# Two-layer hybrid block with latent attention, gated recurrence and retention

A Trainium2 kernel in Tile, and a series of changes to it. Each change is traced through the code, then its result is given.

The kernel runs two layers over 512 tokens held as four 128-token tiles, with a latent-attention branch, a gated recurrence branch and a retention branch, and writes the last 256 tokens. Calls on the `Engine` objects are recorded with the buffers they read and write, then put in an order and emitted to the five engines. Matrix products through `mm3` split each operand into a `F32R` hi part and its remainder and accumulate three matmuls into an `mm` bank; VectorE, ScalarE and GpSimd handle statistics, gates and softmax. Working tiles rotate through tags such as `t2`, `sm` and `st`, constants have a tag of their own, and the framework's dependency tracking supplies every semaphore.

## The inputs

The reference program's inputs, by name, type and shape:

~~~text
x: float32 [1, 256, 1024]
c: float32 [1, 1024]
ctx: float32 [1, 256, 1024]
c_ctx: float32 [1024]
w_mod: float32 [2, 1024, 3072]
b_mod: float32 [2, 3072]
norm_gain: float32 [2, 1024]
w_in: float32 [2, 1024, 10944]
conv_w: float32 [2, 4, 1024]
conv_b: float32 [2, 1024]
lru_wa: float32 [2, 2, 8, 128, 128]
lru_ba: float32 [2, 2, 1024]
lru_wx: float32 [2, 2, 8, 128, 128]
lru_bx: float32 [2, 2, 1024]
lru_lambda: float32 [2, 2, 1024]
ret_theta: float32 [2, 2, 4]
ret_gain: float32 [2, 1024]
mla_q_norm: float32 [2, 384]
mla_w_q_up: float32 [2, 384, 1536]
mla_kv_norm: float32 [2, 256]
mla_w_kv_up: float32 [2, 256, 2048]
mla_g_qn: float32 [2, 128]
mla_g_qr: float32 [2, 64]
mla_g_kn: float32 [2, 128]
mla_g_kr: float32 [2, 64]
w_down_a: float32 [2, 1024, 1024]
w_down_b: float32 [2, 1024, 1024]
w_down_c: float32 [2, 1024, 1024]
w_out: float32 [2, 1024, 1024]
~~~

## The kernel

This version passes the check below. Parts that the changes do not touch are left out, as marked.

~~~python
from contextlib import ExitStack
import heapq
import numpy as np
import concourse.bass as bass
import concourse.tile as tile
from concourse import mybir
from concourse._compat import with_exitstack
from concourse.masks import make_identity
F32 = mybir.dt.float32
F32R = mybir.dt.float32r
AF = mybir.ActivationFunctionType
ALU = mybir.AluOpType
AX = mybir.AxisListType
PSUM = bass.MemoryType.PSUM
D = 1024
DEPTH = 2
NK = D // 128
TOK = 512
NTT = TOK // 128
EPS = 1e-6
SCALE = (128 + 64) ** -0.5
LN16 = 2.772588722239781
NT2 = 21
NSM = 6
NMM = 8
LRU_GROUPS = (tuple((i,) for i in range(8)), ((0, 1), (2, 3), (4, 5), (6, 7)))
MERGE_C = (1.3, 1.2)
MERGE_A = 1.2
RET_RATE = 1.1
UP_RATE = (1.8, 1.8)
HF_ACT = (3, 4)
SELF = {"PE": 0.0, "DVE": 127.0, "ACT": 142.0, "POOL": 130.0}
LATENCY = (650.0, 300.0, 200.0)
SWITCH = 600
WINDOW = {"t2": 12, "sm": 24, "st": 24, "mm": 32}
FIRST = {"mm": 4}
RESERVE = {"t2": 3, "sm": 1, "st": 4, "mm": 1}
NRAW = 5
NHI = 5
NLO = 5
UNIT_KINDS = ["xa", "ga", "q", "k", "v", "gb", "gc", "gma", "gmb", "gmc", "da", "db", "dc", "wo"]
UNIT = {kind: 8 * i for i, kind in enumerate(UNIT_KINDS)}
COLS = {}
# ... lines 44 to 47 left out
NCOL = _n
class View:
    def __init__(self, buf, idx, chain):
        self.buf, self.idx, self.chain = buf, idx, chain
    @property
    def shape(self):
        return (128,) + self.idx.shape
    def _with(self, idx, step):
        return View(self.buf, idx, self.chain + (step,))
    def __getitem__(self, key):
        key = key if isinstance(key, tuple) else (key,)
        return self._with(self.idx[key[1:]], ("get", key))
    def rearrange(self, pattern, **sizes):
        return self._with(_rearrange(self.idx, pattern, sizes), ("rearrange", pattern, sizes))
    def unsqueeze(self, d):
        return self._with(np.expand_dims(self.idx, d - 1), ("unsqueeze", d))
    def to_broadcast(self, shape):
        return self._with(np.broadcast_to(self.idx, tuple(shape[1:])), ("to_broadcast", list(shape)))
    def bitcast(self, dt):
        return self._with(self.idx, ("bitcast", dt))
    def real(self):
        ap = self.buf.tile()
        for step in self.chain:
            if step[0] == "get":
                ap = ap[step[1]]
            elif step[0] == "rearrange":
                ap = ap.rearrange(step[1], **step[2])
            else:
                ap = getattr(ap, step[0])(step[1])
        return ap
# ... lines 78 to 105 left out
class Buf:
    def __init__(self, pool, tag, shape, dtype, psum):
        self.pool, self.tag, self.shape, self.dtype, self.psum = pool, tag, list(shape), dtype, psum
        self.handle = None
        self.writes, self.reads = [], []
        self.users = 0
        self.seq = None
        self.live = False
        self.groups = []
    def tile(self):
        if self.handle is None:
            self.handle = self.pool.tile(self.shape, self.dtype, tag=self.tag, name=self.tag)
        return self.handle
    def view(self):
        n = int(np.prod(self.shape[1:]))
        return View(self, np.arange(n).reshape(self.shape[1:]), ())
# ... lines 122 to 124 left out
    def __init__(self, nc):
        self.nc = nc
        self.ops = []
        self.tags = {}
    def pool(self, pool, tag, bufs, psum=False):
        self.tags[tag] = {"bufs": bufs, "pool": pool, "psum": psum, "queue": []}
    def tile(self, tag, shape, dtype):
        t = self.tags[tag]
        b = Buf(t["pool"], tag, shape, dtype, t["psum"])
        return b.view()
# ... lines 135 to 210 left out
        def push(op):
            heapq.heappush(wait[op.engine], (op.ready, op.prio, n, id(op), op))
# ... lines 213 to 217 left out
        def switch(op):
            return op.table is not None and op.table != table[0]
# ... lines 220 to 316 left out
    def stuck(self, nxt, free, wait, avail):
        msg = [f"free {free}"]
        for e, a in avail.items():
            for pr, _, op in sorted(a)[:3]:
                msg.append(f"{e} {op.method} {pr} {[(b.tag, b.seq, nxt[b.tag]) for b in op.allocs]}")
        raise RuntimeError("\n".join(msg))
    def emit(self, order):
        eng = {"PE": self.nc.tensor, "DVE": self.nc.vector, "ACT": self.nc.scalar, "POOL": self.nc.gpsimd, "SP": self.nc.sync}
        def r(x):
            return x.real() if isinstance(x, View) else x
        for op in order:
            getattr(eng[op.engine], op.method)(*[r(x) for x in op.args], **{k: r(v) for k, v in op.kwargs.items()})
_MASKS = {}
# ... lines 330 to 343 left out
    def __init__(self, rec, name):
        self.rec, self.name = rec, name
    def __getattr__(self, method):
        def call(*args, **kwargs):
            views = [x for x in list(args) + list(kwargs.values()) if isinstance(x, View)]
            outs = [x for x in (args[0], kwargs.get("accum_out")) if isinstance(x, View)]
            ins = [v for v in views if all(v is not o for o in outs)]
            cost, lag = _cost(self.name, method, args, kwargs)
            return self.rec.add(self.name, method, args, kwargs, outs, ins, cost, lag)
        return call
def _latency(a, b):
    return LATENCY[0] if b == "PE" else LATENCY[1] if a == "PE" else LATENCY[2]
def _size(v):
    return v.idx.size
# ... lines 358 to 391 left out
def tile_hybrid(ctx, tc, ins, out):
    nc = tc.nc
    rec = Recorder(nc)
    T, V, A, G, S = (Engine(rec, e) for e in ("PE", "DVE", "ACT", "POOL", "SP"))
    def pool(name, bufs, tags=None, psum=False):
        p = ctx.enter_context(tc.tile_pool(name=name, bufs=bufs, **({"space": PSUM} if psum else {})))
        for tag in tags or [name]:
            rec.pool(p, tag, bufs, psum)
        return p
# ... lines 401 to 412 left out
    def ctile(shape, dt=F32, name=None):
        rec.pool(const, name, 1)
        return rec.tile(name, shape, dt)
    def big(dt=F32R):
        return rec.tile("t2", [128, 1024], dt)
    def small(dt=F32, n=512):
        return rec.tile("sm", [128, n], dt)
    def stat(n=1):
        return rec.tile("st", [128, 16], F32)[:, 0:n]
    def bank():
        return rec.tile("mm", [128, 512], F32)
    class Slab:
        def __init__(self, dt=F32R):
            self.dt, self.t, self.at = dt, None, 1024
        def take(self, n):
            if self.at + n > 1024:
                self.t, self.at = big(self.dt), 0
            self.at += n
            return self.t[:, self.at - n:self.at]
        def pair(self, n):
            if self.at + 2 * n > 1024:
                self.t, self.at = big(self.dt), 0
            return self.take(n), self.take(n)
    def f(ap):
        return ap.bitcast(F32)
    def split(hi, lo, src):
        A.copy(hi, src)
        V.tensor_tensor(lo, src, f(hi), op=ALU.subtract)
    def split_scaled(hi, lo, src, g):
        A.activation(hi, src, AF.Copy, scale=g)
        V.scalar_tensor_tensor(lo, src, g, f(hi), op0=ALU.mult, op1=ALU.subtract)
    def scale_rows(dst, src, r):
        if src.buf.psum:
            A.activation(dst, src, AF.Copy, scale=r)
        else:
            V.tensor_scalar(dst, src, r, None, op0=ALU.mult)
    def mm3(ps, terms, start=True, stop=True):
        n = len(terms)
        for i, (lh, ll, rh, rl) in enumerate(terms):
            T.matmul(ps, lh, rh, start=start and i == 0, stop=False)
            T.matmul(ps, lh, rl, start=False, stop=False)
            T.matmul(ps, ll, rh, start=False, stop=stop and i == n - 1)
    def load_raw(src, n=1024):
        raw = rec.tile("raw", [128, 1024], F32)
        S.dma_start(raw[:, 0:n], src)
        return raw[:, 0:n]
    def load(src, n=1024):
        return split_raw(load_raw(src, n), n)
    def split_raw(raw, n):
        hi = rec.tile("whi", [128, 1024], F32R)[:, 0:n]
        lo = rec.tile("wlo", [128, 1024], F32R)[:, 0:n]
        split(hi, lo, raw)
        return hi, lo
    def unit(l, kind, j):
        return load(ins["wu"][l, UNIT[kind] + j])
    ident = ctile([128, 128], name="ident")
    make_identity(nc, ident.buf.tile())
    nhalf = ctile([128, 8], F32, name="nhalf")
    V.memset(nhalf, -0.5)
    ones = ctile([128, 128], F32R, name="ones")
    V.tensor_scalar(ones, ident, 0.0, 1.0, op0=ALU.mult, op1=ALU.add)
    def cload(name, shape):
        t = ctile(shape, F32, name=name)
        S.dma_start(t, ins[name])
        return t
    cvec = cload("cvec", [128, 2, 8])
    sel = cload("sel", [128, 2])
    cols = cload("cols", [128, DEPTH, NCOL])
    def transpose(dst, src):
        T.transpose(dst, src, ident)
    def power(ss):
        G.tensor_tensor(ss, ss, nhalf[:, 0:ss.shape[-1]], op=ALU.pow)
    def rstd(ss, n):
        V.tensor_scalar(ss, ss, 1.0 / n, EPS, op0=ALU.mult, op1=ALU.add)
        power(ss)
    cf = ctile([128, 2, 8], F32, name="cf")
    cz = ctile([128, 8, 32], F32, name="cz")
    G.memset(cz, 0.0)
    A.activation(cf, cvec, AF.Tanh, scale=0.5)
    V.scalar_tensor_tensor(cf, cf, 1.0, cvec, op0=ALU.add, op1=ALU.mult)
    V.tensor_scalar(cf, cf, 0.5, None, op0=ALU.mult)
    V.tensor_copy(cz[:, :, 0:2].rearrange("p k v -> p v k"), cf)
    def col(l, name, j=0, n=1):
        c = COLS[name] + j
        return cols[:, l, c:c + n]
    def put_columns(l, c, src, gt, sh):
        s = slice(2 * c, 2 * c + 2)
        V.tensor_copy(sh[:, s, :], src[:, 0:2, :])
        ng = col(l, "ng", s.start, 2).unsqueeze(2).to_broadcast([128, 2, 2])
        V.scalar_tensor_tensor(gt[:, s, :], src[:, 2:4, :], 1.0, ng, op0=ALU.add, op1=ALU.mult)
    def mod_pe(l, c, wm, gt, sh):
        ps = bank()
        for kp in range(4):
            raw = wm[c][kp]
            for kk in range(2):
                k = 2 * kp + kk
                q = 32 * (k % 4)
                T.matmul(ps[q:q + 32, :], cz[:, k, :], raw[:, kk * 512:(kk + 1) * 512], start=k < 4, stop=k >= 4)
        m5 = small()
        A.copy(m5, ps)
        pc = bank()
        for ct in range(4):
            T.matmul(pc[:, 2 * ct:2 * ct + 2], m5[:, ct * 128:(ct + 1) * 128], sel, start=True, stop=True)
        t = stat(8).rearrange("p (c v) -> p c v", v=2)
        bc = col(l, "bm", 4 * c, 4).unsqueeze(2).to_broadcast([128, 4, 2])
        V.tensor_tensor(t, pc[:, 0:8].rearrange("p (c v) -> p c v", v=2), bc, op=ALU.add)
        put_columns(l, c, t, gt, sh)
    def mod_acc(l, c, nv, acc):
        for kp in range(4):
            raw = load_raw(ins["wmod"][l, 4 * c + kp])
            for kk in range(2):
                k = 2 * kp + kk
                w = raw[:, kk * 512:(kk + 1) * 512]
                for v in range(nv):
                    d = acc[:, v * 512:(v + 1) * 512]
                    if k == 0:
                        V.tensor_scalar(d, w, cf[:, v, k:k + 1], None, op0=ALU.mult)
                    else:
                        V.scalar_tensor_tensor(d, w, cf[:, v, k:k + 1], d, op0=ALU.mult, op1=ALU.add)
            yield
    def mod_dve(l, gt, sh):
        for c in range(4):
            acc = big(F32)
            yield from mod_acc(l, c, 2, acc)
            t = stat(8).rearrange("p (c v) -> p c v", v=2)
            for v in range(2):
                pt = bank()
                for ct in range(4):
                    transpose(pt[:, ct * 128:(ct + 1) * 128], acc[:, v * 512 + ct * 128:v * 512 + (ct + 1) * 128])
                V.tensor_reduce(t[:, :, v], pt.rearrange("p (c t) -> p c t", c=4), axis=AX.X, op=ALU.add)
            bc = col(l, "bm", 4 * c, 4).unsqueeze(2).to_broadcast([128, 4, 2])
            V.tensor_tensor(t, t, bc, op=ALU.add)
            put_columns(l, c, t, gt, sh)
            yield
    def mod_gates(l, gates):
        nv = len(gates)
        for c in range(2):
            acc = big(F32)
            yield from mod_acc(l, 4 + c, nv, acc)
            hi, lo = big(), big()
            split(hi[:, 0:nv * 512], lo[:, 0:nv * 512], acc[:, 0:nv * 512])
            bg = small()
            S.dma_start(bg, ins["bgate"][l, :, c * 512:(c + 1) * 512])
            for v in range(nv):
                ps = bank()
                s = slice(v * 512, (v + 1) * 512)
                T.matmul(ps, ones, hi[:, s], start=True, stop=False)
                T.matmul(ps, ones, lo[:, s], start=False, stop=True)
                V.tensor_tensor(gates[v][:, c * 512:(c + 1) * 512], ps, bg, op=ALU.add)
            yield
    layer = [0]
    def norm_begin(x):
        xn = big(F32)
        ss = stat()
        A.activation(xn, x, AF.Square, accum_out=ss)
        rstd(ss, D)
        V.tensor_scalar(xn, x, ss, None, op0=ALU.mult)
        return xn
# ... lines 571 to 587 left out
    def norm_channels(xn, kt, gt, sh, hh, hl):
        pt = bank()
        for tt in range(NTT):
            transpose(pt[:, tt * 128:(tt + 1) * 128], xn[tt][:, kt * 128:(kt + 1) * 128])
        hf = small()
        A.activation(hf[:, 0:256], pt[:, 0:256], AF.Identity, scale=gt[:, kt, 1:2], bias=sh[:, kt, 1:2])
        V.tensor_scalar(hf[:, 256:512], pt[:, 256:512], gt[:, kt, 0:1], sh[:, kt, 0:1], op0=ALU.mult, op1=ALU.add)
        split(hh[:, kt, :], hl[:, kt, :], hf)
# ... lines 596 to 614 left out
    def silu_gate(l, kind, j):
        ps = proj(bank(), l, kind, j, l == 1)
        t = small()[:, 0:ps.shape[1]]
        A.activation(t, ps, AF.Tanh, scale=0.5)
        V.scalar_tensor_tensor(t, t, 1.0, ps, op0=ALU.add, op1=ALU.mult)
        return t
    def rope_load(l):
        t = small()
        S.dma_start(t[:, 0:384], ins["mrope"])
        S.dma_start(t[:, 384:512], ins["grope"][l])
        return t
    def rope_tables(l, t=None):
        tabs = []
        t = t or rope_load(l)
        mrope = t[:, 0:384].rearrange("p (a s d) -> p a s d", a=2, s=3)
        grope = t[:, 384:512].rearrange("p (a d) -> p a d", a=2)
        for i in range(2):
            for j in range(2):
                t = rec.tile(f"rt{i}{j}", [128, 3, 64], F32)
                V.tensor_tensor(t, mrope[:, j], grope[:, i:i + 1, :].to_broadcast([128, 3, 64]), op=ALU.mult)
                tabs.append(t)
        return tabs
    def rope_tok(dst, src, r, nh, tt, ct, sn):
        i = 0 if tt < 2 else tt - 1
        x = small().rearrange("p (i h d) -> p i h d", i=4, h=2)
        V.tensor_tensor(x[:, 0, 0:nh], src, r.unsqueeze(2).to_broadcast([128, nh, 64]), op=ALU.mult)
        V.tensor_tensor(x[:, 1, 0:nh], x[:, 0, 0:nh], ct[:, i:i + 1, :].to_broadcast([128, nh, 64]), op=ALU.mult)
        V.tensor_tensor(x[:, 2, 0:nh], x[:, 0, 0:nh], sn[:, i:i + 1, :].to_broadcast([128, nh, 64]), op=ALU.mult)
        for a, b in ((0, 32), (32, 0)):
            V.tensor_tensor(
                dst[:, :, :, a:a + 32],
                x[:, 1, 0:nh, a:a + 32].unsqueeze(2).to_broadcast([128, nh, 2, 32]),
                x[:, 2, 0:nh, b:b + 32].unsqueeze(2).to_broadcast([128, nh, 2, 32]),
                op=ALU.add,
            )
    class Latents:
        def __init__(self, l, tabs):
            self.l, self.tabs = l, tabs
            self.qtt = range(NTT) if l == 0 else (2, 3)
            self.q0 = 0 if l == 0 else 256
            self.kv_banks, self.q_banks = {}, {}
        def project(self, src, n, banks, tts, kps, raws=None):
            hh, hl, hx = hcur
            for kp in kps:
                hi, lo = split_raw(raws[kp], 2 * n) if raws else load(ins[src][self.l, kp], 2 * n)
                for tt in tts:
                    if tt not in banks:
                        banks[tt] = bank()
                    s = slice(tt * 128, (tt + 1) * 128)
                    for kk in range(2):
                        k = 2 * kp + kk
                        w = slice(kk * n, (kk + 1) * n)
                        mm3(banks[tt][:, 0:n], [(hh[:, k, s], hl[:, k, s], hi[:, w], lo[:, w])], start=k == 0, stop=k == 7)
        def kv_project(self, kps, raws=None):
            self.project("wkv", 320, self.kv_banks, range(NTT), kps, raws)
        def q_project(self, kps):
            self.project("wqd", 384, self.q_banks, self.qtt, kps)
        def kv_finish(self):
# ... lines 673 to 676 left out
            tps = [bank() for _ in range(3)]
            for tt in range(NTT):
                ps = self.kv_banks[tt]
                s = slice(tt * 128, (tt + 1) * 128)
                x = small()
                ss = stat(2)
                A.activation(x[:, 0:256], ps[:, 0:256], AF.Square, accum_out=ss[:, 0:1])
                A.activation(x[:, 256:320], ps[:, 256:320], AF.Square, scale=2.0, accum_out=ss[:, 1:2])
                rstd(ss, 256)
# ... lines 686 to 692 left out
        def q_finish(self):
# ... lines 694 to 697 left out
            for tt in self.qtt:
# ... lines 699 to 702 left out
                A.activation(x[:, 0:384], ps[:, 0:384], AF.Square, accum_out=ss)
                rstd(ss, 384)
                scale_rows(x[:, 0:384], ps[:, 0:384], ss)
                for i in range(3):
                    transpose(tps[i][:, s], x[:, i * 128:(i + 1) * 128])
            for i in range(3):
                split_scaled(*self.qt[i], tps[i][:, 0:512 - q0], col(l, "qn", i))
    def mla_up(l, p, lat, hold):
        q0 = lat.q0
        nq = 512 - q0
        slab = Slab()
        kh, kl, vh, vl = (slab.take(1024) for _ in range(4))
        w1h, w1l = load(ins["wup"][l, p, :, 0:1024])
        def heads(t, n):
            return t.rearrange("p (h t) -> p h t", t=n)
        def scaled(dst, src, r):
            V.tensor_tensor(heads(dst, 128), heads(src, 128), r.unsqueeze(2).to_broadcast([128, 2, 128]), op=ALU.mult)
        def normed(dsth, dstl, src, x, r, gain):
            scaled(x, src, r)
            tp = bank()
            for i in range(2):
                transpose(tp[:, i * 128:(i + 1) * 128], x[:, i * 128:(i + 1) * 128])
            split_scaled(dsth, dstl, heads(tp[:, 0:256], 128), gain)
        for tt in range(NTT):
            s = slice(tt * 128, (tt + 1) * 128)
            pk = bank()
# ... lines 729 to 731 left out
            for i in range(2):
                A.activation(x[:, i * 128:(i + 1) * 128], pk[:, i * 128:(i + 1) * 128], AF.Square, accum_out=ss[:, i:i + 1])
            rstd(ss, 128)
            split(vh[:, tt * 256:(tt + 1) * 256], vl[:, tt * 256:(tt + 1) * 256], pk[:, 256:512])
            normed(heads(kh, 512)[:, :, s], heads(kl, 512)[:, :, s], pk[:, 0:256], x[:, 0:256], ss, col(l, "gkn"))
            yield
        slab = Slab()
        qh, ql, qr = (slab.take(2 * nq) for _ in range(3))
        w2h, w2l = load(ins["wup"][l, p, :, 1024:1792], 768)
        w3h, w3l = load(ins["wup"][l, p, :, 1792:2176], 384)
        qw = [(w2h[:, 0:384], w2l[:, 0:384]), (w2h[:, 384:768], w2l[:, 384:768]), (w3h, w3l)]
        for tt in lat.qtt:
            s = slice(tt * 128 - q0, (tt + 1) * 128 - q0)
            pq = bank()
            mm3(pq[:, 0:384], [(lat.qt[i][0][:, s], lat.qt[i][1][:, s], *qw[i]) for i in range(3)])
            ss = stat(4)
            x = small()
            for i in range(2):
                A.activation(x[:, i * 128:(i + 1) * 128], pq[:, i * 128:(i + 1) * 128], AF.Square, accum_out=ss[:, i:i + 1])
            for i in range(2):
                A.activation(x[:, 256 + i * 64:320 + i * 64], pq[:, 256 + i * 64:320 + i * 64], AF.Square, accum_out=ss[:, 2 + i:3 + i])
            V.tensor_scalar(ss[:, 0:2], ss[:, 0:2], 1.0 / 128, EPS, op0=ALU.mult, op1=ALU.add)
            V.tensor_scalar(ss[:, 2:4], ss[:, 2:4], 1.0 / 64, EPS, op0=ALU.mult, op1=ALU.add)
            power(ss)
            normed(heads(qh, nq)[:, :, s], heads(ql, nq)[:, :, s], pq[:, 0:256], x[:, 0:256], ss[:, 0:2], col(l, "gqn"))
            rope_tok(x[:, 256:512].rearrange("p (h e d) -> p h e d", h=2, e=2), pq[:, 256:384].rearrange("p (h d) -> p h d", h=2), ss[:, 2:4], 2, tt, lat.tabs[0], lat.tabs[1])
            tr = bank()
            for i in range(2):
                transpose(tr[:, i * 128:(i + 1) * 128], x[:, 256 + i * 128:384 + i * 128])
            src, dst = heads(tr[:, 0:256], 128), heads(qr, nq)[:, :, s]
            A.copy(dst, src)
            V.tensor_tensor(dst[64:128], src[64:128], f(dst[64:128]), op=ALU.subtract)
            yield
        hold[p] = (kh, kl, vh, vl, qh, ql, qr)
    ys_out = [[], [], []]
    yslab = [None, None, None]
    def put_y(l, br, src):
        hi, lo = yslab[br].pair(512 if l == 0 else 256)
        split(hi, lo, src)
        ys_out[br].append((hi, lo))
    def mla_attn(l, p, lat, hold):
        kh, kl, vh, vl, qh, ql, qr = hold.pop(p)
        kr_h, kr_l = lat.krt
        q0 = lat.q0
        nq = 512 - q0
        for hd in range(2):
            segs = ([(0, 2, 256)] if l == 0 else []) + [(2, 4, 512)]
            po = bank()
            for a, b, nkeys in segs:
                nkt = nkeys // 128
                pts = [bank() for _ in range(nkt // 2)]
                for tt in range(a, b):
                    qs = slice(hd * nq + tt * 128 - q0, hd * nq + (tt + 1) * 128 - q0)
                    ks = slice(hd * 512, hd * 512 + nkeys)
                    sc = bank()[:, 0:nkeys]
                    T.matmul(sc, qh[:, qs], kh[:, ks], start=True, stop=False)
                    T.matmul(sc, qh[:, qs], kl[:, ks], start=False, stop=False)
                    T.matmul(sc, ql[:, qs], kh[:, ks], start=False, stop=False)
                    T.matmul(sc, qr[:, qs], kr_h[:, 0:nkeys], start=False, stop=False)
                    T.matmul(sc, qr[:, qs], kr_l[:, 0:nkeys], start=False, stop=True)
                    mx = stat(3)
                    V.tensor_reduce(mx[:, 0:1], sc, axis=AX.X, op=ALU.max)
                    V.tensor_scalar(mx[:, 1:2], mx[:, 0:1], -SCALE, None, op0=ALU.mult)
                    e = small()[:, 0:nkeys]
                    A.activation(e, sc, AF.Exp, scale=SCALE, bias=mx[:, 1:2], accum_out=mx[:, 2:3])
                    V.reciprocal(mx[:, 0:1], mx[:, 2:3])
                    scale_rows(e, e, mx[:, 0:1])
                    for kt in range(nkt):
                        o = (kt % 2) * 256 + (tt - a) * 128
                        transpose(pts[kt // 2][:, o:o + 128], e[:, kt * 128:(kt + 1) * 128])
                for i in range(nkt // 2):
                    ph, pl = Slab().pair(512)
                    split(ph, pl, pts[i])
                    for kk in range(2):
                        kt = 2 * i + kk
                        vs = slice(kt * 256 + hd * 128, kt * 256 + (hd + 1) * 128)
                        c = slice(kk * 256, (kk + 1) * 256)
                        mm3(po[:, a * 128 - q0:b * 128 - q0], [(vh[:, vs], vl[:, vs], ph[:, c], pl[:, c])], start=kt == 0, stop=kt == nkt - 1)
                yield
            g = silu_gate(l, "gc", 2 * p + hd)
            V.scalar_tensor_tensor(g, po[:, 0:nq], 0.5, g, op0=ALU.mult, op1=ALU.mult)
            put_y(l, 0, g)
            yield
    def lru_blocks(l, ns):
        stt = {}
        for n in ns:
# ... lines 818 to 821 left out
            u3 = u.rearrange("p (s t) -> p s t", s=2)
            A.activation(u3, xp[:, :, 0:256], AF.Identity, scale=col(l, "cw", n), bias=col(l, "cb", n))
            for j in range(1, 4):
                V.scalar_tensor_tensor(u3, xp[:, :, j:j + 256], col(l, "cw", 8 * j + n), u3, op0=ALU.mult, op1=ALU.add)
            uh, ul = Slab().pair(512)
            split(uh, ul, u)
            yield
            wh, wl = load(ins["wlru"][l, n], 512)
            tr, ti = big(F32), big(F32)
            for d in range(2):
                for g, dst in ((0, tr), (1, ti)):
                    pg = bank()
                    s = slice((2 * d + g) * 128, (2 * d + g + 1) * 128)
                    mm3(pg, [(wh[:, s], wl[:, s], uh, ul)])
                    A.activation(dst[:, d * 512:(d + 1) * 512], pg, AF.Tanh, scale=0.5, bias=hb[:, l, 16 * g + 8 * d + n:16 * g + 8 * d + n + 1])
            for d in range(2):
                s = slice(d * 512, (d + 1) * 512)
                V.scalar_tensor_tensor(ti[:, s], ti[:, s], 1.0, u, op0=ALU.add, op1=ALU.mult)
            yield
            th, a, v = big(F32), big(F32), big(F32)
            for d in range(2):
                s = slice(d * 512, (d + 1) * 512)
# ... lines 844 to 942 left out
    def decay_table(l, hd):
        dt = rec.tile("dt", [128, 2, 384], F32)
# ... lines 945 to 976 left out
    def ret_head(l, hd, vt):
# ... lines 978 to 1004 left out
        slab = Slab()
        for mt in range(NTT):
            ctx_q = l == 0 and mt < 2
            c = slice(0, 512) if ctx_q else slice(256 - q0, 512 - q0)
            n = c.stop - c.start
            sc = bank()[:, 0:n]
            ms = slice(mt * 128, (mt + 1) * 128)
            mm3(sc, [(k_[0][:, ms], k_[1][:, ms], q_[0][:, c], q_[1][:, c]) for k_, q_ in zip(qk["k"], qk["q"])])
            o = 128 * (1 - mt % 2)
            pf = small()[:, 0:n]
            if ctx_q:
                V.tensor_tensor(pf.rearrange("p (s t) -> p s t", s=2), sc.rearrange("p (s t) -> p s t", s=2), dt[:, :, o:o + 256], op=ALU.mult)
            else:
                V.tensor_tensor(pf, sc, dt[:, 1 if mt < 2 else 0, o:o + 256], op=ALU.mult)
            pts.append(slab.pair(n))
            split(*pts[-1], pf)
        yield
        tps = [bank(), bank()]
        for tt in (range(NTT) if l == 0 else (2, 3)):
            s = slice(tt * 128 - q0, (tt + 1) * 128 - q0)
            po = bank()
            terms = []
            for mt in range(2 if tt < 2 else 4):
                w = tt * 128 if pts[mt][0].shape[1] == 512 else (tt - 2) * 128
                ws = slice(w, w + 128)
                terms.append((pts[mt][0][:, ws], pts[mt][1][:, ws], *vt[mt]))
            mm3(po[:, 0:256], terms)
            b6, mv = stat(6), stat(3)
            V.bn_stats(b6, po[:, 0:256])
            V.bn_aggr(mv[:, 0:2], b6)
            V.tensor_scalar(mv[:, 1:2], mv[:, 1:2], EPS, None, op0=ALU.add)
            power(mv[:, 1:2])
            on = small()
            V.scalar_tensor_tensor(mv[:, 2:3], mv[:, 0:1], -1.0, mv[:, 1:2], op0=ALU.mult, op1=ALU.mult)
            A.activation(on[:, 0:256], po[:, 0:256], AF.Identity, scale=mv[:, 1:2], bias=mv[:, 2:3])
            for e in range(2):
                transpose(tps[e][:, s], on[:, e * 128:(e + 1) * 128])
        yield
        for e in range(2):
            j = 2 * hd + e
            g = silu_gate(l, "gb", j)
            V.scalar_tensor_tensor(g, tps[e][:, 0:512 - q0], rg[:, l, j:j + 1], g, op0=ALU.mult, op1=ALU.mult)
            put_y(l, 2, g)
            yield
    def drive(*gens):
        gens = [[g, n, 0] for g, n in gens]
        while gens:
            x = min(gens, key=lambda e: (e[2] + 1) / e[1])
            try:
                next(x[0])
                x[2] += 1
            except StopIteration:
                gens.remove(x)
    def chain(*gens):
        for g in gens:
            yield from g
    xt = []
    mods = {}
    hx = rec.tile("hx", [128, 2, 8, 512], F32R)
    hh, hl = hx[:, 0], hx[:, 1]
    hcur[0], hcur[1], hcur[2] = hh, hl, hx
    def new_mod():
        return rec.tile("gt", [128, 8, 2], F32), rec.tile("sh", [128, 8, 2], F32)
    gt, sh = new_mod()
    xn = {}
    lat = Latents(0, None)
    rload = rope_load(0)
    xs = []
    for tt in range(NTT):
        xs.append(big(F32))
        S.dma_start(xs[tt], ins["xin"][tt])
    wm, wkv = {}, {}
    for c in range(4):
        wm[c] = [big(F32) for _ in range(4)]
        for kp in range(4):
            S.dma_start(wm[c][kp], ins["wmod"][0, 4 * c + kp])
        wkv[c] = load_raw(ins["wkv"][0, c], 640)
    for tt in range(NTT):
        xn[tt] = norm_begin(xs[tt])
    for c in range(4):
        mod_pe(0, c, wm, gt, sh)
        for kt in (2 * c, 2 * c + 1):
            norm_channels(xn, kt, gt, sh, hh, hl)
        if c:
            lat.kv_project((c - 1,), wkv)
    lat.kv_project((3,), wkv)
    lat.tabs = rope_tables(0, rload)
    sp = cload("sp", [128, DEPTH, 24])
    rrope = cload("rrope", [128, 2, 256])
    toep = cload("toep", [128, 384])
    def decays():
        n = 24 * DEPTH
        x = sp.rearrange("p l n -> p (l n)")
        ab = small()[:, 0:n]
        V.scalar_tensor_tensor(ab, x, -1.0, x, op0=ALU.mult, op1=ALU.max)
        z = small()[:, 0:n]
        A.activation(z, ab, AF.Exp, scale=-1.0)
        w = small()[:, 0:n]
        V.tensor_scalar(w, z, 2.0, None, op0=ALU.add)
# ... lines 1104 to 1111 left out
        m = small()[:, 0:n]
        V.tensor_scalar(m, x, -1.0, 0.0, op0=ALU.mult, op1=ALU.max)
        V.scalar_tensor_tensor(m, ab, 2.0, m, op0=ALU.mult, op1=ALU.add)
        soft = m.rearrange("p (l n) -> p l n", l=DEPTH)
        p4 = ctile([128, DEPTH, 16], F32, name="p4")
        n4 = ctile([128, DEPTH, 16], F32, name="n4")
        n8 = ctile([128, DEPTH, 16], F32, name="n8")
        lg = ctile([128, DEPTH, 8], F32, name="lg")
        lgx = ctile([128, DEPTH, 8], F32, name="lgx")
        V.tensor_scalar(p4, soft[:, :, 0:16], 4.0, None, op0=ALU.mult)
        V.tensor_scalar(n4, soft[:, :, 0:16], -4.0, None, op0=ALU.mult)
        V.tensor_scalar(n8, soft[:, :, 0:16], -8.0, None, op0=ALU.mult)
        V.tensor_scalar(lg, soft[:, :, 16:24], -1.0, None, op0=ALU.mult)
        V.tensor_scalar(lgx, soft[:, :, 16:24], -256.0, -LN16, op0=ALU.mult, op1=ALU.add)
        nlg = ctile([128, DEPTH, 8], F32, name="nlg")
        V.tensor_scalar(nlg, soft[:, :, 16:24], 1.0, None, op0=ALU.mult)
        hb = ctile([128, DEPTH, 32], F32, name="hb")
        V.tensor_scalar(hb, cols[:, :, COLS["ba"]:COLS["ba"] + 32], 0.5, None, op0=ALU.mult)
        rg = ctile([128, DEPTH, 8], F32, name="rg")
        V.tensor_scalar(rg, cols[:, :, COLS["rg"]:COLS["rg"] + 8], 0.5, None, op0=ALU.mult)
        return p4, n4, n8, lg, nlg, lgx, hb, rg
    for l in range(DEPTH):
# ... lines 1134 to 1176 left out
        if l == 0:
# ... lines 1178 to 1181 left out
            hx = rec.tile("hx", [128, 2, 8, 512], F32R)
            hh, hl = hx[:, 0], hx[:, 1]
        def residual(half, tt, ps):
            hs = slice(half * 512, (half + 1) * 512)
            t = small()
            V.tensor_tensor(t, ps, gates[1 if tt < 2 else 0][:, hs], op=ALU.mult)
            V.tensor_tensor(xt[tt][:, hs], xt[tt][:, hs], t, op=ALU.add)
            if l == DEPTH - 1:
                S.dma_start(out[(tt - 2) * 128:(tt - 1) * 128, hs], xt[tt][:, hs])
# ... lines 1191 to 1219 left out
def pack(inputs):
# ... lines 1221 to 1236 left out
    def chan(w):
        return w.reshape(DEPTH, 8, 128, 8, 128).transpose(0, 3, 2, 1, 4).reshape(DEPTH, 8, 128, 1024)
    def rows(w):
        return w.reshape(DEPTH, 4, 2, 128, 2, 512).transpose(0, 4, 1, 3, 2, 5).reshape(DEPTH, 8, 128, 1024)
    def retperm(w):
        return w.reshape(DEPTH, D, 4, 2, 2, 64).transpose(0, 1, 2, 4, 3, 5).reshape(DEPTH, D, D)
    def ropeperm(w):
        s = w.shape[:-1]
        return w.reshape(s + (2, 2, 16)).swapaxes(-3, -2).reshape(s + (64,))
# ... lines 1246 to 1253 left out
    for k, w in moved.items():
        u[k] = np.concatenate([u[k][0:1], rows(w)[1:2]], axis=0)
    p["wu"] = np.concatenate([u[k] for k in UNIT_KINDS], axis=1)
    kv = np.concatenate([cuts["kvd"], ropeperm(cuts["kr"])], axis=2)
    p["wkv"] = kv.reshape(DEPTH, 4, 2, 128, 320).transpose(0, 1, 3, 2, 4).reshape(DEPTH, 4, 128, 640)
    p["wqd"] = cuts["qd"].reshape(DEPTH, 4, 2, 128, 384).transpose(0, 1, 3, 2, 4).reshape(DEPTH, 4, 128, 768)
    qu = g["mla_w_q_up"].reshape(DEPTH, 3, 128, 4, 2, 192)
    qn = qu[..., 0:128].reshape(DEPTH, 3, 128, 4, 256)
    qr = ropeperm(qu[..., 128:192]).reshape(DEPTH, 3, 128, 4, 128)
    qu = np.concatenate([qn, qr], axis=-1).transpose(0, 3, 2, 1, 4).reshape(DEPTH, 4, 128, 1152)
    kvu = g["mla_w_kv_up"].reshape(DEPTH, 2, 128, 4, 2, 2, 128).transpose(0, 3, 2, 1, 5, 4, 6).reshape(DEPTH, 4, 128, 1024)
    p["wup"] = np.concatenate([kvu, qu], axis=-1)
    lw = np.stack([g["lru_wa"], g["lru_wx"]], axis=2)
    p["wlru"] = lw.transpose(0, 3, 4, 1, 2, 5).reshape(DEPTH, 8, 128, 512)
    def c_(v, n):
        return v.reshape(DEPTH, n, 128).transpose(2, 0, 1)
    p["cols"] = np.concatenate([
        c_(g["norm_gain"], 8), c_(g["conv_w"], 32), c_(g["conv_b"], 8), c_(g["lru_ba"], 16), c_(g["lru_bx"], 16),
        c_(g["ret_gain"], 8), c_(g["mla_q_norm"], 3), c_(g["mla_kv_norm"], 2), c_(g["mla_g_qn"], 1), c_(g["mla_g_kn"], 1), c_(g["b_mod"], 24)], axis=2)
    p["bgate"] = np.broadcast_to(g["b_mod"][:, None, 2048:3072], (DEPTH, 128, 1024))
    theta = np.broadcast_to(g["ret_theta"].reshape(1, DEPTH, 8), (128, DEPTH, 8))
    p["sp"] = np.concatenate([c_(g["lru_lambda"], 16), theta], axis=2)
    gr = np.stack([ropeperm(g["mla_g_qr"]), ropeperm(g["mla_g_kr"])], axis=1)
    p["grope"] = np.broadcast_to(gr[:, None], (DEPTH, 128, 2, 64)).reshape(DEPTH, 128, 128)
    f32 = np.float32
    row = np.repeat(np.arange(4), 64).astype(f32)
    col_ = np.tile(np.arange(64), 4).astype(f32)
    def angles(n):
        inv = (f32(10000.0) ** (-np.arange(n, dtype=f32) / f32(n))).astype(f32)
        return row[:, None] * inv[None], col_[:, None] * inv[None]
    ar, ac = angles(64)
    ang = np.concatenate([ar, ac], axis=1).T
    p["rrope"] = np.stack([np.cos(ang), np.sin(ang)], axis=1)
    ar, ac = angles(16)
    ang = np.concatenate([ar, ac], axis=1).reshape(2, 128, 32).transpose(1, 0, 2)
    cos = np.concatenate([np.ones((128, 1, 32), f32), np.cos(ang)], axis=1)
    sin = np.concatenate([np.zeros((128, 1, 32), f32), np.sin(ang)], axis=1)
    p["mrope"] = np.stack([np.concatenate([cos, cos], axis=2), np.concatenate([sin, -sin], axis=2)], axis=1).reshape(128, 384)
    c = (np.arange(384)[None, :] - 128 - np.arange(128)[:, None]).astype(f32)
    p["toep"] = c
    sel = np.zeros((128, 2), f32)
    for v in range(2):
        sel[v::32, v] = 1.0
    p["sel"] = sel
    return {k: np.ascontiguousarray(v, dtype=f32) for k, v in p.items()}
def kernel(**inputs):
    import concourse.bacc as _bacc
    from concourse.bass_utils import run_bass_kernel_spmd as _run
    arrays = pack(inputs)
    nc = _bacc.Bacc("TRN2", target_bir_lowering=False, num_devices=1)
    ins = {
        name: nc.dram_tensor(f"in_{name}_dram", a.shape, mybir.dt.from_np(a.dtype), kind="ExternalInput").ap()
        for name, a in arrays.items()
    }
    out = nc.dram_tensor("out_0_dram", (256, D), F32, kind="ExternalOutput").ap()
    with tile.TileContext(nc) as tc:
        tile_hybrid(tc, ins, out)
    r = _run(nc, [{f"in_{k}_dram": v for k, v in arrays.items()}], core_ids=[0])
    return r.results[0]["out_0_dram"].reshape(1, 256, D)
~~~

## The check

Each version is built for the chip and then run in the instruction-level simulator with its race detector on. The run must end, and the outputs must be finite and agree with the reference within bounds. A version can fail by a data race (a PSUM bank conflict among them), a semaphore race, a deadlock, NaN or inf, wrong values, a read of memory that it has not written, or a refusal by the build. The simulator fills memory that was never written with NaN and refuses most reads of bytes that still belong to an earlier tile. Tile gives a tile its slot at its first write; tiles of one tag take their slots in the order in which the code first writes them, while other ready work may be reordered; a deadlock over slots is found when the kernel is built.

## Change 1, to the kernel above

~~~diff
--- before.py
+++ after.py
@@ -476,14 +476,13 @@
         S.dma_start(t, ins[name])
         return t
     cvec = cload("cvec", [128, 2, 8])
-    sel = cload("sel", [128, 2])
     cols = cload("cols", [128, DEPTH, NCOL])
     def transpose(dst, src):
         T.transpose(dst, src, ident)
     def power(ss):
         G.tensor_tensor(ss, ss, nhalf[:, 0:ss.shape[-1]], op=ALU.pow)
     def rstd(ss, n):
-        V.tensor_scalar(ss, ss, 1.0 / n, EPS, op0=ALU.mult, op1=ALU.add)
+        G.tensor_scalar(ss, ss, 1.0 / n, EPS, op0=ALU.mult, op1=ALU.add)
         power(ss)
     cf = ctile([128, 2, 8], F32, name="cf")
     cz = ctile([128, 8, 32], F32, name="cz")
@@ -495,6 +494,8 @@
     def col(l, name, j=0, n=1):
         c = COLS[name] + j
         return cols[:, l, c:c + n]
+    gqs = ctile([128, DEPTH, 1], F32, name="gqs")
+    V.tensor_scalar(gqs, cols[:, :, COLS["gqn"]:COLS["gqn"] + 1], SCALE, None, op0=ALU.mult)
     def put_columns(l, c, src, gt, sh):
         s = slice(2 * c, 2 * c + 2)
         V.tensor_copy(sh[:, s, :], src[:, 0:2, :])
@@ -512,10 +513,11 @@
         A.copy(m5, ps)
         pc = bank()
         for ct in range(4):
-            T.matmul(pc[:, 2 * ct:2 * ct + 2], m5[:, ct * 128:(ct + 1) * 128], sel, start=True, stop=True)
+            transpose(pc[:, ct * 128:(ct + 1) * 128], m5[:, ct * 128:(ct + 1) * 128])
         t = stat(8).rearrange("p (c v) -> p c v", v=2)
+        V.tensor_reduce(t, pc.rearrange("p (c g r) -> p c r g", c=4, g=4)[:, :, 0:2, :], axis=AX.X, op=ALU.add)
         bc = col(l, "bm", 4 * c, 4).unsqueeze(2).to_broadcast([128, 4, 2])
-        V.tensor_tensor(t, pc[:, 0:8].rearrange("p (c v) -> p c v", v=2), bc, op=ALU.add)
+        V.tensor_tensor(t, t, bc, op=ALU.add)
         put_columns(l, c, t, gt, sh)
     def mod_acc(l, c, nv, acc):
         for kp in range(4):
@@ -631,7 +633,7 @@
         for i in range(2):
             for j in range(2):
                 t = rec.tile(f"rt{i}{j}", [128, 3, 64], F32)
-                V.tensor_tensor(t, mrope[:, j], grope[:, i:i + 1, :].to_broadcast([128, 3, 64]), op=ALU.mult)
+                V.scalar_tensor_tensor(t, mrope[:, j], 1.0 if i else SCALE, grope[:, i:i + 1, :].to_broadcast([128, 3, 64]), op0=ALU.mult, op1=ALU.mult)
                 tabs.append(t)
         return tabs
     def rope_tok(dst, src, r, nh, tt, ct, sn):
@@ -749,11 +751,9 @@
             for i in range(2):
                 A.activation(x[:, i * 128:(i + 1) * 128], pq[:, i * 128:(i + 1) * 128], AF.Square, accum_out=ss[:, i:i + 1])
             for i in range(2):
-                A.activation(x[:, 256 + i * 64:320 + i * 64], pq[:, 256 + i * 64:320 + i * 64], AF.Square, accum_out=ss[:, 2 + i:3 + i])
-            V.tensor_scalar(ss[:, 0:2], ss[:, 0:2], 1.0 / 128, EPS, op0=ALU.mult, op1=ALU.add)
-            V.tensor_scalar(ss[:, 2:4], ss[:, 2:4], 1.0 / 64, EPS, op0=ALU.mult, op1=ALU.add)
-            power(ss)
-            normed(heads(qh, nq)[:, :, s], heads(ql, nq)[:, :, s], pq[:, 0:256], x[:, 0:256], ss[:, 0:2], col(l, "gqn"))
+                A.activation(x[:, 256 + i * 64:320 + i * 64], pq[:, 256 + i * 64:320 + i * 64], AF.Square, scale=2.0 ** 0.5, accum_out=ss[:, 2 + i:3 + i])
+            rstd(ss, 128)
+            normed(heads(qh, nq)[:, :, s], heads(ql, nq)[:, :, s], pq[:, 0:256], x[:, 0:256], ss[:, 0:2], gqs[:, l, :])
             rope_tok(x[:, 256:512].rearrange("p (h e d) -> p h e d", h=2, e=2), pq[:, 256:384].rearrange("p (h d) -> p h d", h=2), ss[:, 2:4], 2, tt, lat.tabs[0], lat.tabs[1])
             tr = bank()
             for i in range(2):
@@ -790,10 +790,9 @@
                     T.matmul(sc, qr[:, qs], kr_h[:, 0:nkeys], start=False, stop=False)
                     T.matmul(sc, qr[:, qs], kr_l[:, 0:nkeys], start=False, stop=True)
                     mx = stat(3)
-                    V.tensor_reduce(mx[:, 0:1], sc, axis=AX.X, op=ALU.max)
-                    V.tensor_scalar(mx[:, 1:2], mx[:, 0:1], -SCALE, None, op0=ALU.mult)
+                    V.tensor_reduce(mx[:, 1:2], sc, axis=AX.X, op=ALU.max, negate=True)
                     e = small()[:, 0:nkeys]
-                    A.activation(e, sc, AF.Exp, scale=SCALE, bias=mx[:, 1:2], accum_out=mx[:, 2:3])
+                    A.activation(e, sc, AF.Exp, bias=mx[:, 1:2], accum_out=mx[:, 2:3])
                     V.reciprocal(mx[:, 0:1], mx[:, 2:3])
                     scale_rows(e, e, mx[:, 0:1])
                     for kt in range(nkt):
@@ -1078,6 +1077,10 @@
         wm[c] = [big(F32) for _ in range(4)]
         for kp in range(4):
             S.dma_start(wm[c][kp], ins["wmod"][0, 4 * c + kp])
+        if c == 0:
+            for tt in range(NTT):
+                S.dma_start(xs[tt], ins["xin"][tt])
+            rload = rope_load(0)
         wkv[c] = load_raw(ins["wkv"][0, c], 640)
     for tt in range(NTT):
         xn[tt] = norm_begin(xs[tt])
@@ -1291,10 +1294,6 @@
     p["mrope"] = np.stack([np.concatenate([cos, cos], axis=2), np.concatenate([sin, -sin], axis=2)], axis=1).reshape(128, 384)
     c = (np.arange(384)[None, :] - 128 - np.arange(128)[:, None]).astype(f32)
     p["toep"] = c
-    sel = np.zeros((128, 2), f32)
-    for v in range(2):
-        sel[v::32, v] = 1.0
-    p["sel"] = sel
     return {k: np.ascontiguousarray(v, dtype=f32) for k, v in p.items()}
 def kernel(**inputs):
     import concourse.bacc as _bacc
~~~

The change replaces the `sel` matmuls with transposes and a reduction, folds `SCALE` into `gqs` and the query rope tables, simplifies softmax, moves the `rstd` affine to GpSimd, and repeats the `xs` and `rope_load(0)` loads. Two things are to be checked: whether both query parts carry `SCALE` exactly once into `sc`, and whether repeating the loads leaves `xs` and `rload` correct without blocking `sm` or `t2` slots.

`gqs` holds the `gqn` column times `SCALE`; `normed` hands it to `split_scaled`, whose hi and lo parts sum to the query times that gain, while keys keep `col(l, "gkn")`. `pack` stacks `mla_g_qr` before `mla_g_kr`, so the `i = 0` tables are the query pair and take `SCALE`; the others take 1.0. Each term that `rope_tok` adds carries one table factor. Exp has no `scale` and subtracts the maximum of the same `sc`, so both parts are scaled once. Squaring with `2.0 ** 0.5` doubles the 64-wide sums, which suits `rstd(ss, 128)`.

The second DMAs rewrite the same four `xs` tiles with the same `xin` rows, ahead of `norm_begin`; `t2` demand stays 4 + 16 tiles against `NT2 = 21`. The first rope tile has two writers and no reader, so its `sm` slot is released once they finish; `rload` names the second, complete tile.

The `rstd` operands are SBUF tiles, within GpSimd's reach. In `mod_pe` the reduction adds rows 32g + v of `m5`, which `sel` marked.

Verdict: it passes the check.

Result: the version passed the check.

## Change 2, on top of change 1

~~~diff
--- before.py
+++ after.py
@@ -1031,7 +1031,7 @@
             b6, mv = stat(6), stat(3)
             V.bn_stats(b6, po[:, 0:256])
             V.bn_aggr(mv[:, 0:2], b6)
-            V.tensor_scalar(mv[:, 1:2], mv[:, 1:2], EPS, None, op0=ALU.add)
+            G.tensor_scalar(mv[:, 1:2], mv[:, 1:2], EPS, None, op0=ALU.add)
             power(mv[:, 1:2])
             on = small()
             V.scalar_tensor_tensor(mv[:, 2:3], mv[:, 0:1], -1.0, mv[:, 1:2], op0=ALU.mult, op1=ALU.mult)
@@ -1067,11 +1067,7 @@
     gt, sh = new_mod()
     xn = {}
     lat = Latents(0, None)
-    rload = rope_load(0)
-    xs = []
-    for tt in range(NTT):
-        xs.append(big(F32))
-        S.dma_start(xs[tt], ins["xin"][tt])
+    xs = [big(F32) for _ in range(NTT)]
     wm, wkv = {}, {}
     for c in range(4):
         wm[c] = [big(F32) for _ in range(4)]
~~~

The change moves the `EPS` addition in `ret_head` from VectorE to GpSimd and drops the earlier `rope_load(0)` and `xs` loads, keeping those under `if c == 0`. Two things are to be checked: whether the remaining loads fill every `xs` tile and `rload` before their readers, in a workable slot order, and whether the GpSimd instruction's operands lie in SBUF and stay ordered after `bn_aggr`.

`xs = [big(F32) for _ in range(NTT)]` only creates the four tiles; their first write is the DMA under `if c == 0`, which follows the four `wm[0]` loads. All four `xs` tiles are loaded there, and `rope_load(0)` fills columns 0:384 and 384:512 of the tile named `rload`. The readers, `norm_begin(xs[tt])` and `rope_tables(0, rload)`, stand after the loop. The recorded `t2` order is now `wm[0]`, `xs`, then twelve more `wm` tiles: 20 tiles against `NT2 = 21`, which leaves a slot for `xn[0]`. Of the `t2` tiles, `norm_begin(xs[0])` needs only `xs[0]` and `xn[0]`, and `mod_pe(0, ...)` needs no further `t2` tile, so slots come free without any circle.

`mv` is `stat(3)`, an SBUF tile of the `st` tag, so the GpSimd instruction touches no PSUM. `bn_aggr` writes `mv[:, 0:2]` on VectorE, and the GpSimd add reads and rewrites `mv[:, 1:2]`; that overlap gives a tracked cross-engine dependency. `power` follows on the same column, and VectorE's `scalar_tensor_tensor` reads it afterwards. Multiplying nothing and adding the same `EPS`, the statistic is unchanged.

Verdict: it passes the check.

Result: the version passed the check.

## Change 3, on top of change 2

~~~diff
--- before.py
+++ after.py
@@ -790,9 +790,10 @@
                     T.matmul(sc, qr[:, qs], kr_h[:, 0:nkeys], start=False, stop=False)
                     T.matmul(sc, qr[:, qs], kr_l[:, 0:nkeys], start=False, stop=True)
                     mx = stat(3)
-                    V.tensor_reduce(mx[:, 1:2], sc, axis=AX.X, op=ALU.max, negate=True)
+                    V.tensor_reduce(mx[:, 0:1], sc, axis=AX.X, op=ALU.max)
+                    V.tensor_scalar(mx[:, 1:2], mx[:, 0:1], -SCALE, None, op0=ALU.mult)
                     e = small()[:, 0:nkeys]
-                    A.activation(e, sc, AF.Exp, bias=mx[:, 1:2], accum_out=mx[:, 2:3])
+                    A.activation(e, sc, AF.Exp, scale=SCALE, bias=mx[:, 1:2], accum_out=mx[:, 2:3])
                     V.reciprocal(mx[:, 0:1], mx[:, 2:3])
                     scale_rows(e, e, mx[:, 0:1])
                     for kt in range(nkt):
~~~

The change makes `mla_attn` take the plain maximum of `sc`, multiply it by `-SCALE`, and pass `scale=SCALE` to the Exp activation. Two things are to be checked: whether the queries that form `sc` arrive without `SCALE`, given `gqs` and `rope_tables`, so that it is applied exactly once, and whether the bias in `mx[:, 1:2]` matches the scaled maximum that Exp subtracts.

`gqs` is the `gqn` gain times `SCALE`, and `normed(...)` in `mla_up` passes `gqs[:, l, :]` to `split_scaled`, so `qh` and `ql` together hold the scaled query. `rope_tables` multiplies the `i = 0` pair by `SCALE`, and `rope_tok` uses `lat.tabs[0]` and `lat.tabs[1]`, so `qr` is scaled too. All five matmuls into `sc` take one of these three operands as the query. The scores therefore reach softmax with the factor already in them, and `scale=SCALE` in the Exp multiplies them a second time.

The bias is `-SCALE` times the maximum of `sc`, and the Exp input is `SCALE` times `sc`. These agree with each other, so the exponent is at most 0 and nothing overflows.

The logits carry `SCALE` squared, 1/192, in place of 192 to the power -0.5, or 0.0722. A raw gap of 13.86 between two keys should give a weight ratio of exp(-1) = 0.368, but gives exp(-0.0722) = 0.930. The attention weights are far too flat, and finite but wrong sums go through `put_y` into the output.

Verdict: it gives wrong values.

Result: the version gave wrong values.

~~~text
output 0 (1, 256, 1024): relative error 4.989e-01 (under 2e-2 is asked for); farthest at (0, 74, 34): 9.198177337646484 for -13.519817352294922
~~~

## Change 4, on top of change 2

~~~diff
--- before.py
+++ after.py
@@ -633,7 +633,7 @@
         for i in range(2):
             for j in range(2):
                 t = rec.tile(f"rt{i}{j}", [128, 3, 64], F32)
-                V.scalar_tensor_tensor(t, mrope[:, j], 1.0 if i else SCALE, grope[:, i:i + 1, :].to_broadcast([128, 3, 64]), op0=ALU.mult, op1=ALU.mult)
+                V.tensor_tensor(t, mrope[:, j], grope[:, i:i + 1, :].to_broadcast([128, 3, 64]), op=ALU.mult)
                 tabs.append(t)
         return tabs
     def rope_tok(dst, src, r, nh, tt, ct, sn):
@@ -751,9 +751,11 @@
             for i in range(2):
                 A.activation(x[:, i * 128:(i + 1) * 128], pq[:, i * 128:(i + 1) * 128], AF.Square, accum_out=ss[:, i:i + 1])
             for i in range(2):
-                A.activation(x[:, 256 + i * 64:320 + i * 64], pq[:, 256 + i * 64:320 + i * 64], AF.Square, scale=2.0 ** 0.5, accum_out=ss[:, 2 + i:3 + i])
-            rstd(ss, 128)
-            normed(heads(qh, nq)[:, :, s], heads(ql, nq)[:, :, s], pq[:, 0:256], x[:, 0:256], ss[:, 0:2], gqs[:, l, :])
+                A.activation(x[:, 256 + i * 64:320 + i * 64], pq[:, 256 + i * 64:320 + i * 64], AF.Square, accum_out=ss[:, 2 + i:3 + i])
+            V.tensor_scalar(ss[:, 0:2], ss[:, 0:2], 1.0 / 128, EPS, op0=ALU.mult, op1=ALU.add)
+            V.tensor_scalar(ss[:, 2:4], ss[:, 2:4], 1.0 / 64, EPS, op0=ALU.mult, op1=ALU.add)
+            power(ss)
+            normed(heads(qh, nq)[:, :, s], heads(ql, nq)[:, :, s], pq[:, 0:256], x[:, 0:256], ss[:, 0:2], col(l, "gqn"))
             rope_tok(x[:, 256:512].rearrange("p (h e d) -> p h e d", h=2, e=2), pq[:, 256:384].rearrange("p (h d) -> p h d", h=2), ss[:, 2:4], 2, tt, lat.tabs[0], lat.tabs[1])
             tr = bank()
             for i in range(2):
~~~

The change returns `rope_tables` to a plain product and `mla_up` to the gain `col(l, "gqn")`, with separate divisors of 128 and 64 for the query statistics. Two things are to be checked: whether `SCALE` still reaches the scores once somewhere before or inside the Exp of `mla_attn`, and whether each pair of columns in `ss` gets the divisor that its Square sums need.

`normed(...)` in `mla_up` now takes `col(l, "gqn")`, the plain gain, so `qh` and `ql` carry no `SCALE`. `rope_tables` forms `mrope` times `grope` alone, so `qr`, built from `lat.tabs[0]` and `lat.tabs[1]`, carries none either. The tile `gqs` is still computed but has lost its reader. In `mla_attn`, unchanged from the version it starts from, `tensor_reduce` takes the negated maximum of `sc` and the Exp runs with only `bias=mx[:, 1:2]`. No step from the query to the exponent multiplies by `SCALE`.

The statistics hold: columns 0:2 of `ss` sum 128 plain squares and are multiplied by 1/128, and columns 2:4 sum 64 plain squares and are multiplied by 1/64, before one `power(ss)`.

The bias and the Exp input share their units, so the exponent stays at or below 0 and no infinity arises. The logits are 1/0.0722 = 13.86 times too large. A raw gap of 1 should weigh as exp(-0.0722) = 0.930, but weighs exp(-1) = 0.368. Softmax is far too sharp, and the attention branch delivers wrong values.

Verdict: it gives wrong values.

Result: the version gave wrong values.

~~~text
output 0 (1, 256, 1024): relative error 2.266e-01 (under 2e-2 is asked for); farthest at (0, 98, 34): -2.4577198028564453 for 15.345849990844727
~~~

## Change 5, to the kernel above

~~~diff
--- before.py
+++ after.py
@@ -790,10 +790,9 @@
                     T.matmul(sc, qr[:, qs], kr_h[:, 0:nkeys], start=False, stop=False)
                     T.matmul(sc, qr[:, qs], kr_l[:, 0:nkeys], start=False, stop=True)
                     mx = stat(3)
-                    V.tensor_reduce(mx[:, 0:1], sc, axis=AX.X, op=ALU.max)
-                    V.tensor_scalar(mx[:, 1:2], mx[:, 0:1], -SCALE, None, op0=ALU.mult)
+                    V.tensor_reduce(mx[:, 1:2], sc, axis=AX.X, op=ALU.max, negate=True)
                     e = small()[:, 0:nkeys]
-                    A.activation(e, sc, AF.Exp, scale=SCALE, bias=mx[:, 1:2], accum_out=mx[:, 2:3])
+                    A.activation(e, sc, AF.Exp, bias=mx[:, 1:2], accum_out=mx[:, 2:3])
                     V.reciprocal(mx[:, 0:1], mx[:, 2:3])
                     scale_rows(e, e, mx[:, 0:1])
                     for kt in range(nkt):
~~~

The change has `mla_attn` write the negated row maximum of `sc` straight into `mx[:, 1:2]` and run Exp with no `scale` argument. Two things are to be checked: whether the scores in `sc` already contain `SCALE` through the query gain and rope tables, and whether `mx[:, 1:2]` holds the negated maximum in the same units as the Exp input.

In this kernel `split_scaled` gives `qh` and `ql` the gain `col(l, "gqn")`, and `rope_tables` is the plain product of `mrope` and `grope`, so `qr` has no extra factor. The removed lines are where the scores met `SCALE`: once in the bias through `-SCALE`, once in the Exp through `scale=SCALE`. The diff edits no writer of `qh`, `ql`, `qr` or the key tiles, so `sc` holds the same raw scores as before, and the factor is now applied nowhere.

`tensor_reduce` with `negate=True` puts minus the row maximum of `sc` into `mx[:, 1:2]`, and the Exp adds that to the same unscaled `sc`. The units match, the largest exponent is 0 and the sum in `mx[:, 2:3]` is finite.

What is computed is the softmax of the raw scores instead of the scores times 192 to the power -0.5 = 0.0722. Every gap between keys is 13.86 times too wide: a raw gap of 5 should weigh exp(-0.361) = 0.697 and weighs exp(-5) = 0.0067. The weights collapse towards the top key, so the attention sums in `po` are wrong.

Verdict: it gives wrong values.

Result: the version gave wrong values.

~~~text
output 0 (1, 256, 1024): relative error 2.266e-01 (under 2e-2 is asked for); farthest at (0, 98, 34): -2.457730531692505 for 15.345849990844727
~~~

## Change 6, on top of change 2

~~~diff
--- before.py
+++ after.py
@@ -633,7 +633,7 @@
         for i in range(2):
             for j in range(2):
                 t = rec.tile(f"rt{i}{j}", [128, 3, 64], F32)
-                V.scalar_tensor_tensor(t, mrope[:, j], 1.0 if i else SCALE, grope[:, i:i + 1, :].to_broadcast([128, 3, 64]), op0=ALU.mult, op1=ALU.mult)
+                V.tensor_tensor(t, mrope[:, j], grope[:, i:i + 1, :].to_broadcast([128, 3, 64]), op=ALU.mult)
                 tabs.append(t)
         return tabs
     def rope_tok(dst, src, r, nh, tt, ct, sn):
@@ -751,9 +751,11 @@
             for i in range(2):
                 A.activation(x[:, i * 128:(i + 1) * 128], pq[:, i * 128:(i + 1) * 128], AF.Square, accum_out=ss[:, i:i + 1])
             for i in range(2):
-                A.activation(x[:, 256 + i * 64:320 + i * 64], pq[:, 256 + i * 64:320 + i * 64], AF.Square, scale=2.0 ** 0.5, accum_out=ss[:, 2 + i:3 + i])
-            rstd(ss, 128)
-            normed(heads(qh, nq)[:, :, s], heads(ql, nq)[:, :, s], pq[:, 0:256], x[:, 0:256], ss[:, 0:2], gqs[:, l, :])
+                A.activation(x[:, 256 + i * 64:320 + i * 64], pq[:, 256 + i * 64:320 + i * 64], AF.Square, accum_out=ss[:, 2 + i:3 + i])
+            V.tensor_scalar(ss[:, 0:2], ss[:, 0:2], 1.0 / 128, EPS, op0=ALU.mult, op1=ALU.add)
+            V.tensor_scalar(ss[:, 2:4], ss[:, 2:4], 1.0 / 64, EPS, op0=ALU.mult, op1=ALU.add)
+            power(ss)
+            normed(heads(qh, nq)[:, :, s], heads(ql, nq)[:, :, s], pq[:, 0:256], x[:, 0:256], ss[:, 0:2], col(l, "gqn"))
             rope_tok(x[:, 256:512].rearrange("p (h e d) -> p h e d", h=2, e=2), pq[:, 256:384].rearrange("p (h d) -> p h d", h=2), ss[:, 2:4], 2, tt, lat.tabs[0], lat.tabs[1])
             tr = bank()
             for i in range(2):
@@ -790,9 +792,10 @@
                     T.matmul(sc, qr[:, qs], kr_h[:, 0:nkeys], start=False, stop=False)
                     T.matmul(sc, qr[:, qs], kr_l[:, 0:nkeys], start=False, stop=True)
                     mx = stat(3)
-                    V.tensor_reduce(mx[:, 1:2], sc, axis=AX.X, op=ALU.max, negate=True)
+                    V.tensor_reduce(mx[:, 0:1], sc, axis=AX.X, op=ALU.max)
+                    V.tensor_scalar(mx[:, 1:2], mx[:, 0:1], -SCALE, None, op0=ALU.mult)
                     e = small()[:, 0:nkeys]
-                    A.activation(e, sc, AF.Exp, bias=mx[:, 1:2], accum_out=mx[:, 2:3])
+                    A.activation(e, sc, AF.Exp, scale=SCALE, bias=mx[:, 1:2], accum_out=mx[:, 2:3])
                     V.reciprocal(mx[:, 0:1], mx[:, 2:3])
                     scale_rows(e, e, mx[:, 0:1])
                     for kt in range(nkt):
~~~

The change returns `rope_tables`, the query normalisation in `mla_up` and the softmax in `mla_attn` to unscaled queries with `SCALE` applied at the Exp, while `gqs` is still computed. Two things are to be checked: whether `SCALE` enters both the nope and rope parts of the scores exactly once, and whether the now unread `gqs` tile leaves the build and the slot allocation sound.

`normed(...)` passes `col(l, "gqn")` to `split_scaled`, so `qh` and `ql` are unscaled, and `rope_tables` is again `mrope` times `grope`, so `qr` is unscaled. The five matmuls add the nope and rope products into one `sc`. The Exp multiplies that sum by `scale=SCALE`, and its bias is the maximum of `sc` times `-SCALE`, so the exponent is `SCALE` times (`sc` minus its maximum). Both parts meet the factor once, at the same instruction. The query statistics agree with this: plain squares over 128 elements are multiplied by 1/128, those over 64 by 1/64, and `power(ss)` covers all four columns.

`gqs` is made by `ctile`, which gives it a tag of its own with one buffer, and holds `DEPTH` = 2 floats per partition. Its single `tensor_scalar` reads `cols`, which is loaded above it, and writes the whole tile. No other tile shares that tag, so no first write ever waits for its slot, and a tile that is written but never read leaves no reader to order. The dead instruction changes no other value.

Verdict: it passes the check.

Result: the version passed the check.
